# A change to a kernel

A Trainium2 kernel in Tile for eight cores. Each change is traced through the code before it is run; then its result is given, and at the end why.

## The inputs

From the reference program:

~~~python
D_MODEL = 1024
BATCH = 1
SEQ = 512
DEPTH = 2
GRID_W = 64
CTX_LEN = 256
N_MIXERS = 4
GROUP_W = D_MODEL // N_MIXERS
MIX_W = N_MIXERS * GROUP_W
HEAD_DIM = 64
N_FOURIER = GROUP_W // HEAD_DIM
N_DIFF = GROUP_W // HEAD_DIM
DIFF_QK = HEAD_DIM // 2
DIFF_V = HEAD_DIM
N_NA = GROUP_W // HEAD_DIM
NA_KH_MAX = 8
NA_KW = 16
N_GMLP = GROUP_W // HEAD_DIM
CHUNK = 128
D_FF = 2816
CONV_W = 3
ROPE_BASE = 10000.0
Q_BLOCK = 128
EPS = 1e-6
IN_W = GROUP_W + 3 * GROUP_W + 3 * GROUP_W + 2 * GROUP_W
kernel_name = "hybrid_fourier_diffattn_natten_gmlp_dit"
_drawn_inputs = setup_float32
def setup_float32(seed: int = 0) -> dict:
    key = jax.random.key(0)
    ks = jax.random.split(key, 24)
    f32 = jnp.float32
    def nrm(k, shape, s):
        return jax.random.normal(k, shape, f32) * s
    def gain(k, shape):
        return 1.0 + 0.02 * jax.random.normal(k, shape, f32)
    return {
        "x": nrm(ks[0], (BATCH, SEQ, D_MODEL), 1.0),
        "c": nrm(ks[1], (BATCH, D_MODEL), 1.0),
        "ctx": nrm(ks[2], (BATCH, CTX_LEN, D_MODEL), 1.0),
        "c_ctx": nrm(ks[3], (D_MODEL,), 1.0),
        "w_ada": nrm(ks[4], (DEPTH, D_MODEL, 6 * D_MODEL), 0.5 * D_MODEL ** -0.5),
        "b_ada": nrm(ks[5], (DEPTH, 6 * D_MODEL), 0.02),
        "g_mix": gain(ks[6], (DEPTH, D_MODEL)),
        "g_ffn": gain(ks[7], (DEPTH, D_MODEL)),
        "w_in": nrm(ks[8], (DEPTH, D_MODEL, IN_W), D_MODEL ** -0.5),
        "w_out": nrm(ks[9], (DEPTH, MIX_W, D_MODEL), MIX_W ** -0.5),
        "diff_qn": gain(ks[10], (DEPTH, DIFF_QK)),
        "diff_kn": gain(ks[11], (DEPTH, DIFF_QK)),
        "diff_lam": nrm(ks[12], (DEPTH, 4, DIFF_QK), 0.1),
        "diff_subln": gain(ks[13], (DEPTH, DIFF_V)),
        "na_qn": gain(ks[14], (DEPTH, HEAD_DIM)),
        "na_kn": gain(ks[15], (DEPTH, HEAD_DIM)),
        "na_rpb": nrm(ks[16], (DEPTH, N_NA, 2 * NA_KH_MAX - 1, 2 * NA_KW - 1), 0.02),
        "gmlp_norm": gain(ks[17], (DEPTH, GROUP_W)),
        "gmlp_ws": nrm(ks[18], (DEPTH, N_GMLP, CHUNK, CHUNK), CHUNK ** -0.5),
        "gmlp_b": nrm(ks[19], (DEPTH, N_GMLP, CHUNK), 0.02),
        "ffn_up": nrm(ks[20], (DEPTH, D_MODEL, 2 * D_FF), D_MODEL ** -0.5),
        "ffn_conv": nrm(ks[21], (DEPTH, CONV_W, 2 * D_FF), CONV_W ** -0.5),
        "ffn_conv_b": nrm(ks[22], (DEPTH, 2 * D_FF), 0.02),
        "ffn_down": nrm(ks[23], (DEPTH, D_FF, D_MODEL), D_FF ** -0.5),
    }
def setup_float32(seed=0):
    import zlib
    import numpy as np
    out = dict(_drawn_inputs(seed))
    spreads = {}
    factors = {'g_mix': 8.0,
     'g_ffn': 6.458,
     'diff_qn': 8.0,
     'diff_kn': 8.0,
     'diff_lam': 3.23,
     'diff_subln': 64.0,
     'na_qn': 8.0,
     'na_kn': 8.0,
     'na_rpb': 64.0,
     'gmlp_norm': 8.0,
     'gmlp_b': 8.0,
     'ffn_conv_b': 7.07}
    for name, (base, spread) in spreads.items():
        noise = np.random.default_rng([zlib.crc32(name.encode()), seed]).standard_normal(out[name].shape)
        drawn = base * np.exp(spread * noise) if base else spread * noise
        out[name] = jnp.asarray(drawn.astype(out[name].dtype))
    for name, factor in factors.items():
        out[name] = (out[name] * factor).astype(out[name].dtype)
    return out
def setup_inputs():
    return {k: jnp.asarray(v).astype(jnp.bfloat16) for k, v in setup_float32(0).items()}
~~~

## The kernel

This version passes the check below. Parts that the changes do not touch are left out, as marked.

~~~python
import math
import numpy as np
from concourse import mybir
import concourse.bass as bass
F32 = mybir.dt.float32
F16 = mybir.dt.float16
BF = mybir.dt.bfloat16
ALU = mybir.AluOpType
AF = mybir.ActivationFunctionType
X = mybir.AxisListType.X
XY = mybir.AxisListType.XY
G8 = [list(range(8))]
EPS = 1e-6
NEG = -30000.0
ASC = 16.0
# ... lines 16 to 28 left out
def _tables():
    t = {}
    rope = np.zeros((8, 96, 2, 16), np.float32)
    fr = 10000.0 ** (-np.arange(8) / 8.0)
    for r in range(8):
        ang = np.concatenate([np.full((64, 1), r) * fr, np.arange(64)[:, None] * fr], -1)
        rope[r, :64, 0] = np.cos(ang)
# ... lines 36 to 55 stand in the diff
    t["mq"] = m.astype(np.float32)
    t["id32"] = np.eye(128, dtype=np.float32)
    t["comb"] = np.tile(np.eye(64, dtype=np.float32), (2, 2))
    t["id16"] = np.eye(128, dtype=np.float16)
    sel = np.zeros((65, 96), np.float16)
# ... lines 61 to 67 left out
    t["sel2"] = np.concatenate([sel[:32], sel[64:]], 0)
    js = np.zeros((2, 64, 32), np.float16)
# ... lines 70 to 72 left out
    t["jsel"] = js.reshape(128, 32)
    return t
def kernel(tc, ins, outs):
    nc = tc.nc
    V, S, PE, SP, GP = nc.vector, nc.scalar, nc.tensor, nc.sync, nc.gpsimd
    out = outs[0]
    tabs = _tables()
    dt_ = {k: nc.inline_tensor(v, name="tab_" + k) for k, v in tabs.items()}
    def bc(ap, ax, n):
        a = ap.unsqueeze(ax)
        sh = list(a.shape)
        sh[ax] = n
        return a.to_broadcast(sh)
    pid = SP.partition_id()
    cc_ = pid % 2
# ... lines 88 to 94 left out
    ):
        cnt = [0]
        def after(a, b, sync=False):
# ... lines 98 to 108 left out
        def P32():
            return psp.tile([128, 2, 512], F32, tag="p", name="p")
        def C(shape, dt, name):
            return cst.tile(shape, dt, name=name)
# ... lines 113 to 118 left out
        def fill(p, b, n=4):
            for i in range(n):
                PE.matmul(p[:, b, 384:512], lhsT=wz[:, 0:128], rhs=wz[:, 0:128], start=True, stop=True)
        def P16(dt=F16):
            return psp.tile([128, 2, 1024], dt, tag="p", name="p")
        def CL(shape, dt, name):
            return wk.tile(shape, dt, tag=name, name=name)
# ... lines 126 to 128 left out
        SP.dma_start(out=sv[:, 0:1], in_=ins["c"][0, :].unsqueeze(1))
        SP.dma_start(out=sv[:, 1:2], in_=ins["c_ctx"][:].unsqueeze(1))
        rp = C([15, 2, 31], BF, "rp")
        SP.dma_start(out=rp[:], in_=ins["na_rpb"][:, 0].rearrange("l a b -> a l b"))
        wa_first = wk2.tile([128, 2048], BF, tag="wa", name="wa")
        SP.dma_start(out=wa_first[:], in_=ins["w_ada"][0, :, 0:2048])
        SP.dma_start(out=xb[0:64, :], in_=ins["x"][0, :, :])
        SP.dma_start(out=xb[64:96, :], in_=ins["ctx"][0, :, :])
        sel = C([65, 96], F16, "sel")
        GP.dma_start(out=sel[:], in_=dt_["sel"][:])
        id32 = C([128, 128], F32, "id32")
        GP.dma_start(out=id32[:], in_=dt_["id32"][:])
        sel2 = C([33, 96], F16, "sel2")
        GP.dma_start(out=sel2[:], in_=dt_["sel2"][:])
        comb = C([128, 128], F32, "comb")
        GP.dma_start(out=comb[:], in_=dt_["comb"][:])
        id16 = C([128, 128], F16, "id16")
        GP.dma_start(out=id16[:], in_=dt_["id16"][:])
        Mr = [None] * 3
        Mr[0] = wk2.tile([65, 2048], F16, tag="Mr", name="Mr")
        GP.dma_start(out=Mr[0][64:65, :], in_=ins["b_ada"][0:1, 0:2048])
# ... lines 150 to 163 left out
        def load_win(l, gate, g1=None):
            wc = wts.tile([128, 8, 1024], BF, tag="C", name="winc")
# ... lines 166 to 168 left out
            for w, a, b, o in ((wc, 256, 768, 0), (wa_, 768, 1280, 256), (wa_, 1280, 1792, 768), (wa_, 0, 256, 0)):
                yield
                gated(SP.dma_start(out=w[:, :, o:o + b - a], in_=src[:, :, a:b]), gate[0])
            yield wc, wa_
        def load_wout(l, gate):
            w = wts.tile([128, 4, 2, 1024], BF, tag="B", name="wout")
            for m in range(4):
                gated(SP.dma_start(out=w[(m % 2) * 64:(m % 2) * 64 + 64, :, m // 2, :],
                                   in_=ins["w_out"][l, m * 256:(m + 1) * 256, :].rearrange("(h p) n -> p h n", p=64)), gate)
            return w
        def load_wup(l, gate):
            w = wts.tile([128, 8, 704], BF, tag="wup", name="wup")
            src = ins["ffn_up"][l].rearrange("(k p) n -> p k n", p=128)
            for q in range(2):
                gated(SP.dma_start(out=w[:, :, q * 352:(q + 1) * 352], in_=src[:, :, bass.ds(pid * 352 + q * 2816, 352)]), gate)
            return w
        def load_wdn(l, gate):
            w = wts.tile([128, 3, 1024], BF, tag="wdn", name="wdn")
            src = ins["ffn_down"][l]
            gated(SP.dma_start(out=w[:, 0:2, :], in_=src[bass.ds(pid * 352, 256), :].rearrange("(j p) n -> p j n", p=128)), gate)
            gated(SP.dma_start(out=w[0:96, 2, :], in_=src[bass.ds(pid * 352 + 256, 96), :]), gate)
            return w
        def load_wa(l, ch, gate):
            wa = wk2.tile([128, 2048], BF, tag="wa", name="wa")
            gated(SP.dma_start(out=wa[:], in_=ins["w_ada"][l, :, ch * 2048:(ch + 1) * 2048]), gate)
# ... lines 194 to 202 stand in the diff
        SP.dma_start(out=mq[:], in_=dt_["mq"][bass.ds(cc_ * 32, 32), :])
        pad = wk.tile([15, 2, 128], BF, tag="lo", name="pad")
        V.memset(pad[:], 0.0)
        V.tensor_copy(pad[:, :, 48:79], rp[:])
        dp = drp.tile([15, 2, 128], BF, tag="dp", name="dp")
        SP.dma_start(out=dp[:], in_=pad[:])
        T = C([64, 2, 15, 64], BF, "T")
        for l in range(2):
            SP.dma_start(out=T[:, l], in_=bass.AP(tensor=dp[:].tensor, offset=dp[:].offset + l * 128, ap=[[1, 64], [256, 15], [1, 64]]))
        wgate = [None]
# ... lines 213 to 219 stand in the diff
        la_ = [None]
        def lc_a_load(l):
            q = S if l == 0 else SP
            qk = wk.tile([96, 2, 32], BF, tag="lc_qk", name="qk")
            q.dma_start(out=qk[:, 0, :], in_=ins["diff_qn"][l, :].partition_broadcast(96))
            q.dma_start(out=qk[:, 1, :], in_=ins["diff_kn"][l, :].partition_broadcast(96))
            gn = wk.tile([96, 2, 64], BF, tag="lc_gn", name="gn")
            q.dma_start(out=gn[:, 0, :], in_=ins["na_qn"][l, :].partition_broadcast(96))
            q.dma_start(out=gn[:, 1, :], in_=ins["na_kn"][l, :].partition_broadcast(96))
            GG[l] = CL([96, 256], BF, "GG")
            q.dma_start(out=GG[l][:], in_=ins["gmlp_norm"][l, :].partition_broadcast(96))
            sl = wk.tile([128, 64], BF, tag="lc_sl", name="sl")
            q.dma_start(out=sl[:], in_=ins["diff_subln"][l, :].partition_broadcast(128))
            lb = wk.tile([128, 4, 32], BF, tag="lc_lb", name="lb")
            q.dma_start(out=lb[:].rearrange("p a b -> p (a b)"), in_=ins["diff_lam"][l].rearrange("a b -> (a b)").partition_broadcast(128))
            la_[0] = (qk, gn, sl, lb)
        def lc_a(l, hold):
            qk, gn, sl, lb = la_[0]
            lam_init = 0.8 - 0.6 * math.exp(-0.3 * l)
            lp = wk.tile([128, 2, 32], F32, tag="lc_lp", name="lp")
            lb2 = lb[:].rearrange("p (a e) b -> p a e b", e=2)
            after(V.tensor_tensor(lp[:], lb2[:, :, 0, :], lb2[:, :, 1, :], ALU.mult), hold)
# ... lines 242 to 260 left out
            after(V.tensor_scalar(GS[l][:], sl[:], 1.0 - lam_init, None, ALU.mult), hold)
        raw_ = [None]
        def lc_raw(l):
            wsl = wk.tile([64, 128], BF, tag="lc_wsl", name="wsl")
            wsc = wk.tile([64, 128], BF, tag="lc_wsc", name="wsc")
            for q in range(2):
                SP.dma_start(out=wsl[q * 32:q * 32 + 32, :], in_=ins["gmlp_ws"][l, 0, bass.ds(cc_ * 32 + q * 64, 32), :])
            for q in range(4):
                SP.dma_start(out=wsc[q * 16:q * 16 + 16, :], in_=ins["gmlp_ws"][l, 0, bass.ds(cc_ * 16 + q * 32, 16), :])
            BB[l] = CL([128, 128], BF, "BB")
            gbv = ins["gmlp_b"][l, 0, :]
            for q in range(2):
                SP.dma_start(out=BB[l][64:128, q * 32:q * 32 + 32], in_=ins["gmlp_b"][l, 0, bass.ds(cc_ * 32 + q * 64, 32)].partition_broadcast(64))
            for q in range(4):
                SP.dma_start(out=BB[l][64:128, 64 + q * 16:64 + q * 16 + 16], in_=ins["gmlp_b"][l, 0, bass.ds(cc_ * 16 + q * 32, 16)].partition_broadcast(64))
            cr = wk.tile([4, 704], BF, tag="lc_cr", name="cr")
            for q in range(2):
                SP.dma_start(out=cr[0:3, q * 352:(q + 1) * 352], in_=ins["ffn_conv"][l, :, bass.ds(pid * 352 + q * 2816, 352)])
                SP.dma_start(out=cr[3:4, q * 352:(q + 1) * 352], in_=ins["ffn_conv_b"][l:l + 1, bass.ds(pid * 352 + q * 2816, 352)])
            raw_[0] = (wsl, wsc, cr)
        def lc_b(l):
            Tm = wk.tile([32, 15, 64], F16, tag="mB", name="Tm")
            pt = P32()
# ... lines 284 to 294 stand in the diff
                eng(bQ[l][(r % 4) * 32:(r % 4) * 32 + 32, r // 4, :], Tm[:, 7 - r:15 - r, :].rearrange("p a b -> p (a b)"))
# ... lines 296 to 316 stand in the diff
        V.tensor_copy(s4[:, 0:2], sf[:])
        V.tensor_tensor(s4[:, 2:4], sf[:], s4[:, 0:2], ALU.subtract)
        def ada(l, ch, wa):
            mh = wk.tile([36, 2048], F16, tag="mh", name="mh")
            for q in range(2):
                pm = P32()
                for b in range(2):
                    PE.matmul(pm[0:4, b, :], lhsT=s4[:], rhs=wa[:, q * 1024 + b * 512:q * 1024 + b * 512 + 512], start=True, stop=True)
                pf = pm[0:4].rearrange("p a b -> p (a b)")
                ev = S.copy(mh[0:4, q * 1024:(q + 1) * 1024], pf)
                if ch == 0:
                    ev = V.tensor_tensor(mh[32:36, q * 1024:(q + 1) * 1024], pf, mh[0:4, q * 1024:(q + 1) * 1024], ALU.subtract)
            if (l, ch) != (0, 0):
                Mr[ch] = wk2.tile([65, 2048], F16, tag="Mr", name="Mr")
                br = 64 if ch == 0 else 32
                GP.dma_start(out=Mr[ch][br:br + 1, :], in_=ins["b_ada"][l:l + 1, ch * 2048:(ch + 1) * 2048])
            os_ = [Mr[ch][32 * q:32 * q + 32, :] for q in range(2 if ch == 0 else 1)]
            with tc.collective(replica_groups=G8, shared_outs=os_, sems=1) as cl:
                (r,) = cl.sems
                inc = sum(cl.remote_dma_broadcast_einops(o, mh[32 * q:32 * q + 4], remote_sem=r, repeat="R p f -> S (R p) f") for q, o in enumerate(os_))
                cl.wait_inc(r, inc, acquire=os_)
            return ev
        def mod(seg, g, tag, half=False):
            pm = P32()
# ... lines 341 to 349 left out
            pf = pm[0:n].rearrange("p a b -> p (a b)")[:, 0:w]
# ... lines 351 to 359 left out
        def rstd(ss, scale=1.0, src=None):
# ... lines 361 to 372 left out
        idb = C([128, 128], BF, "idb")
# ... lines 374 to 385 left out
        jk0 = wk.tile([96, 1024], F32, tag="junk", name="jk0")
        S.activation(jk0[:], x[:], AF.Square, scale=1.0 / 32, accum_out=ss0[:])
        rstd(ss0[:])
        h = wk.tile([96, 1024], F32, tag="h", name="h")
        V.scalar_tensor_tensor(h[:], x[:], ss0[:], gcur[:], ALU.mult, ALU.mult)
        gcur = load_g("g_ffn", 0)
        pm1, pm0 = P32(), P32()
        M0 = wk.tile([96, 1024], F32, tag="mB", name="M0")
        for b in range(2):
            c_ = slice(b * 512, b * 512 + 512)
            PE.matmul(pm0[0:96, b, :], lhsT=sel[:], rhs=Mr[0][:, c_], start=True, stop=True)
            PE.matmul(pm1[0:96, b, :], lhsT=sel[:], rhs=Mr[0][:, 1024 + b * 512:1536 + b * 512], start=True, stop=True)
            S.copy(M0[:, c_], pm0[0:96, b, :])
# ... lines 399 to 405 stand in the diff
            os_ = [o for o, _ in pairs]
            kw = dict(rearrange=pat.replace(" s ", " S ")) if " s " in pat else dict(repeat=pat)
            with tc.collective(replica_groups=G8, shared_outs=os_, sems=len(pairs)) as cl:
                incs = [cl.remote_dma_broadcast_einops(o, i, remote_sem=r, **kw) for (o, i), r in zip(pairs, cl.sems)]
                for o, inc, r in zip(os_, incs, cl.sems):
                    cl.wait_inc(r, inc, acquire=[o])
# ... lines 412 to 417 stand in the diff
            lo = wk.tile([128, 8, 96], F16, tag="lo", name="lo")
            for q in range(2):
                hv = hi[:, q * 4:q * 4 + 4, :].rearrange("p k t -> p (k t)")
                S.copy(hv, pT[:, q, 0:384])
                V.tensor_tensor(lo[:, q * 4:q * 4 + 4, :].rearrange("p k t -> p (k t)"), pT[:, q, 0:384], hv, ALU.subtract)
            pA = P32()
            pB = P32()
            pC = P32()
            for k in range(8):
                mm0 = PE.matmul(pA[0:96, 1, :], lhsT=hi[:, k, :], rhs=winc[:, k, 512:1024], start=k == 0, stop=k == 7)
            for k in range(8):
                PE.matmul(pA[0:96, 0, :], lhsT=hi[:, k, :], rhs=winc[:, k, 0:512], start=k == 0, stop=False)
            for k in range(8):
                PE.matmul(pA[0:96, 0, :], lhsT=lo[:, k, :], rhs=winc[:, k, 0:512], start=False, stop=k == 7)
            if l == 0:
                lc_b(0)
            for k in range(8):
                PE.matmul(pB[0:96, 0, :], lhsT=hi[:, k, :], rhs=wina[:, k, 256:768], start=k == 0, stop=k == 7)
                PE.matmul(pB[0:96, 1, :], lhsT=hi[:, k, :], rhs=wina[:, k, 768:1280], start=k == 0, stop=k == 7)
            for k in range(8):
                PE.matmul(pC[0:96, 0, 0:256], lhsT=hi[:, k, :], rhs=wina[:, k, 0:256], start=k == 0, stop=k == 7)
# ... lines 439 to 447 left out
            jk = wk.tile([96, 1024], F32, tag="junk", name="jk")
# ... lines 449 to 452 left out
            V.tensor_reduce(s16[:], sq.rearrange("p (g d) -> p g d", d=32), X, ALU.add)
            rstd(s16[:], 1.0 / 32)
            V.tensor_tensor(xr.rearrange("p (g d) -> p g d", d=32), pA[0:96, 0, :].rearrange("p (g d) -> p g d", d=32), bc(s16[:], 2, 32), ALU.mult)
            V.tensor_tensor(t1.rearrange("p (a g d) -> p a g d", a=2, d=32), xr.rearrange("p (a g d) -> p a g d", a=2, d=32), bc(CG[l][:], 2, 8), ALU.mult)
            for a in range(2):
                xv = xr[:, a * 256:(a + 1) * 256].rearrange("p (g s d) -> p g s d", s=2, d=16)
                tv = t2[:, a * 256:(a + 1) * 256].rearrange("p (g s d) -> p g s d", s=2, d=16)
                for s in range(2):
# ... lines 461 to 468 stand in the diff
            V.tensor_tensor(QS[:, 0, :, 1, :], qv[:, 0], QS[:, 0, :, 0, :], ALU.subtract)
            V.tensor_tensor(QS[:, 1, :, 2, :], qv[:, 1], QS[:, 1, :, 0, :], ALU.subtract)
            GP.tensor_copy(QS[:, 0, :, 2, :], QS[:, 0, :, 0, :])
            GP.tensor_copy(QS[:, 1, :, 1, :], QS[:, 1, :, 0, :])
            pq = P16()
            for a in range(2):
                for g in range(8):
                    PE.transpose(pq[0:96, a, g * 96:g * 96 + 96], QS[:, a, g, :, :].rearrange("p a b -> p (a b)"), id16[0:96, 0:96])
            pq0 = pq[0:96, 0, 0:768].rearrange("p (h i t) -> p h i t", h=4, i=2)
            sbq = SBq[:].rearrange("p (h c) f -> p h c f", c=2)
# ... lines 479 to 483 left out
            S.copy(sbq[:, :, 0, 96:288], pq1)
# ... lines 485 to 488 left out
            V.tensor_reduce(s8[:], sq.rearrange("p (g d) -> p g d", d=64), X, ALU.add)
            rstd(s8[:], 1.0 / 64)
            V.tensor_tensor(xr.rearrange("p (g d) -> p g d", d=64), pBf[:, 256:768].rearrange("p (g d) -> p g d", d=64), bc(s8[:], 2, 64), ALU.mult)
            NS = wk.tile([96, 2, 4, 64], F16, tag="NS", name="NS")
            V.tensor_tensor(NS[:], xr.rearrange("p (a g d) -> p a g d", a=2, d=64), bc(GN[l][:], 2, 4), ALU.mult)
            pn = P16()
            for a in range(2):
                for g in range(4):
                    PE.transpose(pn[0:64, 0, (a * 4 + g) * 96:(a * 4 + g) * 96 + 96], NS[:, a, g, :], id16[0:96, 0:96])
            sbr = SBr[:].rearrange("p (h c) f -> p h c f", c=2)
            pn0 = pn[0:64, 0, 0:384].rearrange("p (h t) -> p h t", h=4)
            pn1 = pn[0:64, 0, 384:768].rearrange("p (h t) -> p h t", h=4)
            for c in range(2):
                V.tensor_copy(sbr[0:64, :, c, 0:32], pn0[:, :, c * 32:c * 32 + 32])
                V.tensor_copy(sbr[0:64, :, c, 32:48], pn0[:, :, 64 + c * 16:64 + c * 16 + 16])
                S.copy(sbr[0:64, :, c, 48:144], pn1)
# ... lines 505 to 507 left out
            tl(S.copy, 144, pC[0:96, 0, 0:256].rearrange("p (h d) -> p h d", h=4))
            tl(S.copy, 208, pBf[:, 0:256].rearrange("p (h d) -> p h d", h=4))
            tl(S.copy, 273, pBf[:, 768:1024].rearrange("p (h d) -> p h d", h=4))
            sg = wk.tile([96, 4, 64], F32, tag="sgt", name="sgt")
            V.tensor_tensor(sg[:], gv[:], gv[:], ALU.mult)
            s4g = wk.tile([96, 4], F32, tag="s4g", name="s4g")
            V.tensor_reduce(s4g[:], sg[:], X, ALU.add)
            rstd(s4g[:], 1.0 / 64)
# ... lines 516 to 522 stand in the diff
                lc_b2(0)
            warm(8)
            pu = P16()
            for g in range(4):
                PE.transpose(pu[64:128, 0, g * 96:g * 96 + 96], u[:, g * 64:g * 64 + 64], id16[0:96, 0:96])
            uT = wk.tile([128, 4, 96], F16, tag="uT", name="uT")
# ... lines 529 to 661 stand in the diff
            yd = wk.tile([128, 2, 3, 64], F16, tag="yd", name="yd")
            V.reciprocal(rl[:, 0:nch, 0:2], pov[:, :, :, 64])
            V.tensor_scalar(rl[:, 0:nch, 1], rl[:, 0:nch, 1], LAM[l][:], None, ALU.mult)
            V.tensor_tensor(o1[:, 0:nch], pov[:, :, 0, 0:64], bc(rl[:, 0:nch, 0], 2, 64), ALU.mult)
            V.tensor_tensor(o2[:, 0:nch], pov[:, :, 1, 0:64], bc(rl[:, 0:nch, 1], 2, 64), ALU.mult)
            V.tensor_tensor(o1[:, 0:nch], o1[:, 0:nch], o2[:, 0:nch], ALU.subtract)
            V.tensor_tensor(o2[:, 0:nch], o1[:, 0:nch], o1[:, 0:nch], ALU.mult)
            so = wk.tile([128, 3], F32, tag="so", name="so")
            V.tensor_reduce(so[:, 0:nch], o2[:, 0:nch], X, ALU.add)
            rstd(so[:, 0:nch], 1.0 / 64)
            V.tensor_tensor(o1[:, 0:nch], o1[:, 0:nch], bc(so[:, 0:nch], 2, 64), ALU.mult)
            V.tensor_tensor(yd[:, 0, 0:nch], o1[:, 0:nch], bc(GS[l][:], 1, nch), ALU.mult)
            poN = P32()
            pon = values(poN, 0, 2)
            V.reciprocal(rl[:, 0:nch, 2], pon[:, :, 64])
            V.tensor_tensor(yd[:, 1, 0:nch], pon[:, :, 0:64], bc(rl[:, 0:nch, 2], 2, 64), ALU.mult)
            py = P16()
            for j in range(nch):
                PE.transpose(py[64:128, 0, j * 128:j * 128 + 128], yd[:, 0, j, :], id16[:])
                PE.transpose(py[0:64, 1, j * 128:j * 128 + 128], yd[:, 1, j, :], id16[:])
            V.tensor_copy(Ys[64:128, :, 0, 0:32], py[64:128, 0, 0:256].rearrange("p (r t) -> p r t", t=32))
            S.copy(Ys[0:64, :, 1, 0:32], py[0:64, 1, 0:256].rearrange("p (r t) -> p r t", t=32))
# ... lines 684 to 696 left out
            YT = wk.tile([128, 4, 2, 96], F16, tag="lo", name="YT")
# ... lines 698 to 704 left out
            po = P32()
# ... lines 706 to 718 left out
                tt = wk.tile([np_, w], F32, tag="junk", name="tt")
# ... lines 720 to 730 left out
            if half:
                pc = P32()
# ... lines 733 to 742 left out
            if half:
                for k in range(4):
                    o = pT[:, 0, k * 128:k * 128 + 128]
                    PE.matmul(o, lhsT=y16[:, k * 128:(k + 1) * 128], rhs=id16[:], start=True, stop=False)
                    for f in range(2):
                        ch = 1024 + f * 512 + k * 128
# ... lines 749 to 756 left out
            for kh in range(2):
                h2 = wk.tile([128, 4, n], F16, tag="hi" if kh == 0 else "lo", name="h2")
# ... lines 759 to 765 left out
                H = wk.tile([128, 8, 4, n], F16, tag=f"H{kh}", name="H")
# ... lines 767 to 774 left out
            As = wk.tile([128, 3, 768], F16, tag="rb", name="As")
# ... lines 776 to 791 left out
            def conv(t):
                s_, j = t // 3, t % 3
                cn = 96 if j == 2 else 128
                pf = pt_[t][0:cn].rearrange("p a b -> p (a b)")
# ... lines 796 to 800 left out
                if s_ == 0:
                    sg2 = wk2.tile([128, 768], F16, tag="sg2", name="sg2")
# ... lines 803 to 883 left out
        tt = wk.tile([128, 512], F32, tag="junk", name="tt")
# ... lines 885 to 894 left out
~~~

## The check

Each version is built for the chip and then run in the instruction-level simulator with its race detector on. The run must end, and the outputs must be finite and agree with the reference within bounds. A version can fail by a data race, a semaphore race, a deadlock, NaN or inf, wrong values, a read of memory that it has not written, or a refusal by the build. The simulator fills memory that was never written with NaN and refuses most reads of bytes that still belong to an earlier tile. Tile gives a tile its slot at its first write; tiles of one tag take their slots in the order in which the code first writes them, while other ready work may be reordered; a deadlock over slots is found when the kernel is built.

## Change 1, to the kernel above

~~~diff
--- before.py
+++ after.py
@@ -36,20 +36,22 @@
         rope[r, :64, 1] = np.sin(ang)
         rope[r, 64:, 0] = 1.0
     t["rope"] = rope.reshape(8 * 96, 32)
-    dft = np.zeros((2, 96, 8, 512), np.float64)
+    dft = np.zeros((2, 128, 2560), np.float64)
+    p = np.arange(128)
     for c in range(2):
         kl = (np.arange(8)[:, None] * 64 + c * 32 + np.arange(32)).reshape(-1)
         kc = (np.arange(8)[:, None] * 32 + c * 16 + np.arange(16)).reshape(-1)
-        for R in range(8):
-            a = 2 * np.pi * ((R * 64 + np.arange(64))[:, None] * kl % 512) / 512
-            dft[c, :64, R, :256] = np.cos(a) / math.sqrt(512)
-            dft[c, :64, R, 256:] = np.sin(a) / math.sqrt(512)
-            a = 2 * np.pi * ((R * 32 + np.arange(32))[:, None] * kc % 256) / 256
-            dft[c, 64:, R, :128] = np.cos(a) / 16
-            dft[c, 64:, R, 128:256] = np.sin(a) / 16
-    t["dft"] = dft.reshape(2 * 96, 4096).astype(np.float16)
+        for k in range(4):
+            a = 2 * np.pi * ((k * 128 + p)[:, None] * kl % 512) / 512
+            dft[c, :, k * 512:k * 512 + 256] = np.cos(a) / math.sqrt(512)
+            dft[c, :, k * 512 + 256:k * 512 + 512] = np.sin(a) / math.sqrt(512)
+        for k in range(2):
+            a = 2 * np.pi * ((k * 128 + p)[:, None] * kc % 256) / 256
+            dft[c, :, 2048 + k * 256:2176 + k * 256] = np.cos(a) / 16
+            dft[c, :, 2176 + k * 256:2304 + k * 256] = np.sin(a) / 16
+    t["dft"] = dft.reshape(2 * 128, 2560).astype(np.float16)
     a = 2 * np.pi * (np.arange(64)[:, None] * np.arange(64) % 64) / 64
-    t["dd"] = np.concatenate([np.cos(a), -np.sin(a)], 1).astype(np.float16) / np.float16(8)
+    t["dd"] = np.concatenate([np.cos(a), -np.sin(a)], 0).astype(np.float16) / np.float16(8)
     j = np.arange(64)
     c0 = np.clip(j - 8, 0, 48)
     m = np.where((j[None, :] >= c0[:, None]) & (j[None, :] < c0[:, None] + 16), 0.0, NEG)
@@ -194,9 +196,9 @@
             return wa
         rope = C([96, 2, 16], F32, "rope")
         SP.dma_start(out=rope[:].rearrange("p a b -> p (a b)"), in_=dt_["rope"][bass.ds(pid * 96, 96), :])
-        dd = C([64, 128], F16, "dd")
+        dd = C([128, 64], F16, "dd")
         S.dma_start(out=dd[:], in_=dt_["dd"][:])
-        dft = C([96, 8, 512], F16, "dft")
+        dft = C([128, 2560], F16, "dft")
         jsel = C([64, 32], F16, "jsel")
         SP.dma_start(out=jsel[:], in_=dt_["jsel"][bass.ds(cc_ * 64, 64), :])
         mq = C([32, 64], F32, "mq")
@@ -213,7 +215,10 @@
         wgen = load_win(0, wgate)
         next(wgen)
         SBr = C([96, 8, 402], F16, "SBr")
-        Gr = C([96, 8, 402], F16, "Gr")
+        Gr = C([128, 8, 402], F16, "Gr")
+        GP.memset(Gr[96:128], 1.0)
+        Qd = C([128, 2, 384], F16, "Qd")
+        Qn = C([128, 384], F16, "Qn")
         GP.memset(SBr[:], 1.0)
         Ys = C([128, 8, 2, 48], F16, "Ys")
         CG, SG, GN, GG, GS, LAM, bQ, TK, WsT, WsC, BB, CW = ([None, None] for _ in range(12))
@@ -284,11 +289,12 @@
             for b, lo_, n_ in ((0, 0, 8), (1, 8, 7)):
                 PE.matmul(pt[0:32, b, 0:n_ * 64], lhsT=jsel[:], rhs=T[:, l, lo_:lo_ + n_, :].rearrange("p a b -> p (a b)"), start=True, stop=True)
                 V.tensor_tensor(Tm[:, lo_:lo_ + n_, :], pt[0:32, b, 0:n_ * 64].rearrange("p (a b) -> p a b", b=64), bc(mq[:], 1, n_), ALU.add)
-            TK[l] = CL([64, 15, 32], F16, "TK")
+            TK[l] = CL([128, 15, 32], F16, "TK")
             pk = P16()
             for a_ in range(15):
                 PE.transpose(pk[0:64, 0, (14 - a_) * 32:(14 - a_) * 32 + 32], Tm[:, a_, :], id16[0:32, 0:32])
-            V.tensor_copy(TK[l][:].rearrange("p a b -> p (a b)"), pk[0:64, 0, 0:480])
+            V.tensor_copy(TK[l][0:64].rearrange("p a b -> p (a b)"), pk[0:64, 0, 0:480])
+            V.tensor_copy(TK[l][64:128, 1:15].rearrange("p a b -> p (a b)"), pk[0:64, 0, 0:448])
             bQ[l] = CL([128, 2, 512], F16, "bQ")
             for r in range(8):
                 eng = GP.tensor_copy if l == 0 else (V.tensor_copy if r % 2 else S.copy)
@@ -296,21 +302,18 @@
         def lc_b2(l):
             wsl, wsc, cr = raw_[0]
             pw = P16(BF)
-            for q in range(2):
-                PE.transpose(pw[0:64, 0, q * 64:q * 64 + 64], wsl[:, q * 64:q * 64 + 64], idb[0:64, 0:64])
-            for q in range(4):
-                PE.transpose(pw[64:96, 1, q * 64:q * 64 + 64], wsc[:, q * 32:q * 32 + 32], idb[0:64, 0:64])
-            WsT[l] = CL([64, 2, 64], BF, "WsT")
-            V.tensor_copy(WsT[l][:].rearrange("p a b -> p (a b)"), pw[0:64, 0, 0:128])
-            WsC[l] = CL([96, 4, 64], BF, "WsC")
-            V.tensor_copy(WsC[l][64:96].rearrange("p a b -> p (a b)"), pw[64:96, 1, 0:256])
-            pc = P16(BF)
+            PE.transpose(pw[:, 0, 0:64], wsl[:], idb[0:64, 0:64])
+            PE.transpose(pw[:, 0, 64:128], wsc[:], idb[0:64, 0:64])
+            WsT[l] = CL([128, 2, 64], BF, "WsT")
+            V.tensor_copy(WsT[l][:].rearrange("p a b -> p (a b)"), pw[:, 0, 0:128])
             CW[l] = C([128, 6, 4], F32, f"CW{l}")
             for t in range(6):
                 n = 96 if t % 3 == 2 else 128
                 o = (t // 3) * 352 + (t % 3) * 128
-                PE.transpose(pc[0:n, 0, t * 4:t * 4 + 4], cr[:, o:o + n], idb[0:4, 0:4])
-                V.tensor_scalar(CW[l][0:n, t, :], pc[0:n, 0, t * 4:t * 4 + 4], 1.0 if t < 3 else 1.0 / ASC, None, ALU.mult)
+                PE.transpose(pw[0:n, 1, t * 4:t * 4 + 4], cr[:, o:o + n], idb[0:4, 0:4])
+            for t in (0, 3):
+                V.tensor_scalar(CW[l][:, t:t + 2, :], pw[:, 1, t * 4:t * 4 + 8].rearrange("p (a b) -> p a b", b=4), 1.0 if t < 3 else 1.0 / ASC, None, ALU.mult)
+                V.tensor_scalar(CW[l][0:96, t + 2, :], pw[0:96, 1, t * 4 + 8:t * 4 + 12], 1.0 if t < 3 else 1.0 / ASC, None, ALU.mult)
         sf = C([128, 2], F32, "sf")
         silu0 = S.activation(sf[:], sv[:], AF.Silu)
         s4 = C([128, 4], F16, "s4")
@@ -399,7 +402,7 @@
             V.scalar_tensor_tensor(h[:, c_], pm1[0:96, b, :], 1.0, h[:, c_], ALU.add, ALU.mult)
             hl = V.tensor_tensor(h[:, c_], h[:, c_], M0[:, c_], ALU.add)
         lc_raw(0)
-        SP.dma_start(out=dft[:].rearrange("p a b -> p (a b)"), in_=dt_["dft"][bass.ds(cc_ * 96, 96), :])
+        SP.dma_start(out=dft[:], in_=dt_["dft"][bass.ds(cc_ * 128, 128), :])
         was = [load_wa(0, 1, None), load_wa(0, 2, None)]
         wout = load_wout(0, None)
         def exchange(*pairs, pat="R p s f -> S p R f"):
@@ -412,6 +415,8 @@
         for l in range(2):
             lat_only = l == 1
             lc_a(l, hl)
+            GP.memset(Qd[96:128], 0.0)
+            GP.memset(Qn[64:128], 0.0)
             table(GELU)
             pT = transp_h(h)
             hi = wk.tile([128, 8, 96], F16, tag="hi", name="hi")
@@ -461,8 +466,8 @@
                     (GP if a == 0 else V).tensor_tensor(tv[:, :, s, :], xv[:, :, 1 - s, :], bc(SG[l][:, a, s * 16:s * 16 + 16], 1, 8), ALU.mult)
             V.tensor_tensor(t1, t1, t2, ALU.add)
             SBq = wk.tile([96, 8, 288], F16, tag="sb", name="SBq")
-            Gq = wk.tile([97, 8, 288], F16, tag="rb", name="Gq")
-            GP.memset(Gq[96:97, :, :], 1.0)
+            Gq = wk.tile([128, 8, 288], F16, tag="rb", name="Gq")
+            GP.memset(Gq[96:128, :, :], 1.0)
             QS = wk2.tile([96, 2, 8, 3, 32], F16, tag="tz0", name="QS")
             qv = t1.rearrange("p (a g d) -> p a g d", a=2, d=32)
             S.copy(QS[:, :, :, 0, :], qv)
@@ -516,7 +521,7 @@
             V.tensor_tensor(gv[:], gv[:], bc(s4g[:], 2, 64), ALU.mult)
             for c in range(2):
                 V.tensor_tensor(sbr[:, :, c, 338:402], gv[:], GG[l][:].rearrange("p (h d) -> p h d", h=4), ALU.mult)
-            exchange((Gq[0:96], SBq[:]), (Gr[:], SBr[:]))
+            exchange((Gq[0:96], SBq[:]), (Gr[0:96], SBr[:]))
             ada(l, 1, was[0])
             ada(l, 2, was[1])
             if l == 0:
@@ -529,133 +534,129 @@
             V.tensor_copy(uT[64:128].rearrange("p a b -> p (a b)"), pu[64:128, 0, 0:384])
             nch = 2 if lat_only else 3
             nq = 256 if lat_only else 384
-            Qd = wk.tile([97, 2, 384], F16, tag="hi", name="Qd")
-            Qn = wk.tile([65, 384], F16, tag="Qn", name="Qn")
             gqv = Gq[0:96, :, 0:96].rearrange("p r (i t) -> p i r t", i=2)
-            V.tensor_copy(Qd[0:96, :, 0:256].rearrange("p i (r t) -> p i r t", t=32), gqv[:, :, :, 0:32])
+            for i in range(2):
+                V.tensor_copy(Qd[0:96, i, 0:256].rearrange("p (r t) -> p r t", t=32), gqv[:, i, :, 0:32])
+                if not lat_only and i == 0:
+                    V.tensor_copy(Qd[0:96, :, 256:384].rearrange("p i (r t) -> p i r t", t=16), gqv[:, :, :, 32:48])
+            gate1 = GP.tensor_copy(Qn[0:64, 0:256].rearrange("p (r t) -> p r t", t=32), Gr[0:64, :, 0:32])
             if not lat_only:
-                V.tensor_copy(Qd[0:96, :, 256:384].rearrange("p i (r t) -> p i r t", t=16), gqv[:, :, :, 32:48])
-            mxd = wk.tile([128, 2, 4], F32, tag="mxd", name="mxd")
-            for i in range(2):
-                for j in range(2):
-                    p = P32()
-                    for b in range(2):
-                        PE.matmul(p[:, b, 0:384], lhsT=Qd[0:96, i, j * 128:j * 128 + 128], rhs=Gq[0:96, b * 4:b * 4 + 4, 96 + i * 96:192 + i * 96], start=True, stop=True)
-                        fill(p, b)
-                    V.tensor_reduce(mxd[:, i, j:j + 1], p[:, :, 0:384], XY, ALU.max)
-            if not lat_only:
-                p = P32()
-                for i in range(2):
-                    PE.matmul(p[:, 0, i * 256:i * 256 + 256], lhsT=Qd[0:96, i, 256:384], rhs=Gq[0:96, :, 160 + i * 96:192 + i * 96], start=True, stop=True)
-                V.tensor_reduce(mxd[:, 0:2, 2], p[:, 0, :].rearrange("p (i t) -> p i t", i=2), X, ALU.max)
-            mnd = wk.tile([128, 2, 4], F16, tag="mnd", name="mnd")
-            V.tensor_scalar(mnd[:, :, 0:nch], mxd[:, :, 0:nch], -1.0, None, ALU.mult)
-            pm = P16()
-            for i in range(2):
-                for j in range(nch):
-                    PE.transpose(pm[96:97, 0, (i * 3 + j) * 128:(i * 3 + j) * 128 + 128], mnd[:, i, j:j + 1], id16[:])
-            V.tensor_copy(Qd[96:97, :, 0:nq], pm[96:97, 0, 0:768].rearrange("p (i t) -> p i t", i=2)[:, :, 0:nq])
-            gate1 = V.tensor_copy(Qn[0:64, 0:256].rearrange("p (r t) -> p r t", t=32), Gr[0:64, :, 0:32])
-            if not lat_only:
-                V.tensor_copy(Qn[0:64, 256:384].rearrange("p (r t) -> p r t", t=16), Gr[0:64, :, 32:48])
-            mxn = wk.tile([128, 4], F32, tag="mxn", name="mxn")
-            for j in range(2):
+                GP.tensor_copy(Qn[0:64, 256:384].rearrange("p (r t) -> p r t", t=16), Gr[0:64, :, 32:48])
+            Vl = wk.tile([128, 4, 258], F16, tag="Vl", name="Vl")
+            Vc = wk.tile([128, 2, 258], F16, tag="Vc", name="Vc")
+            for e in range(2):
+                GP.tensor_copy(Vl[e * 64:e * 64 + 64], Gr[0:64, e::2, 144:402])
+            for b in range(4):
+                GP.tensor_copy(Vc[b * 32:b * 32 + 32], Gr[64:96, b::4, 144:402])
+            mxd = wk.tile([128, 3, 4], F16, tag="mxd", name="mxd")
+            def S1(i, j):
                 p = P32()
                 for b in range(2):
-                    PE.matmul(p[:, b, 0:384], lhsT=Qn[0:64, j * 128:j * 128 + 128], rhs=Gr[0:64, b * 4:b * 4 + 4, 48:144], start=True, stop=False)
-                    PE.matmul(p[:, b, 0:384].rearrange("p (r t) -> p r t", t=96)[:, :, 0:64], lhsT=id16[:], rhs=bQ[l][:, j, b * 256:b * 256 + 256], start=False, stop=True)
-                    fill(p, b, 2)
-                V.tensor_reduce(mxn[:, j:j + 1], p[:, :, 0:384], XY, ALU.max)
+                    if i < 2:
+                        PE.matmul(p[:, b, 0:384], lhsT=Qd[:, i, j * 128:j * 128 + 128], rhs=Gq[:, b * 4:b * 4 + 4, 96 + i * 96:192 + i * 96], start=True, stop=True)
+                    else:
+                        PE.matmul(p[:, b, 0:384], lhsT=Qn[:, j * 128:j * 128 + 128], rhs=Gr[:, b * 4:b * 4 + 4, 48:144], start=True, stop=False)
+                        PE.matmul(p[:, b, 0:384].rearrange("p (r t) -> p r t", t=96)[:, :, 0:64], lhsT=id16[:], rhs=bQ[l][:, j, b * 256:b * 256 + 256], start=False, stop=True)
+                V.tensor_reduce(mxd[:, i, j:j + 1], p[:, :, 0:384], XY, ALU.max)
+            def S1c(ii):
+                p = P32()
+                for q, i in enumerate(ii):
+                    if i < 2:
+                        PE.matmul(p[:, 0, q * 256:q * 256 + 256], lhsT=Qd[:, i, 256:384], rhs=Gq[:, :, 160 + i * 96:192 + i * 96], start=True, stop=True)
+                    else:
+                        PE.matmul(p[:, 0, q * 256:q * 256 + 256], lhsT=Qn[:, 256:384], rhs=Gr[:, :, 112:144], start=True, stop=True)
+                n_ = len(ii)
+                V.tensor_reduce(mxd[:, ii[0]:ii[0] + n_, 2], p[:, 0, 0:n_ * 256].rearrange("p (i t) -> p i t", i=n_), X, ALU.max)
+            def neg(i):
+                p = P32()
+                row = 96 if i < 2 else 64
+                for j in range(nch):
+                    PE.matmul(p[row:row + 1, 0, j * 128:j * 128 + 128], lhsT=mxd[:, i, j:j + 1], rhs=id16[:], start=True, stop=True)
+                dst = Qd[96:97, i, 0:nq] if i < 2 else Qn[64:65, 0:nq]
+                S.activation(dst, p[row:row + 1, 0, 0:nq], AF.Copy, scale=-1.0)
+            PL = wk.tile([128, 3, 4, 256], F16, tag="H0", name="PL")
+            PX = wk.tile([128, 3, 2, 384], F16, tag="H1", name="PX")
+            def scoresL(i):
+                p = P32()
+                for k in range(4):
+                    o = p[:, k // 2, (k % 2) * 256:(k % 2) * 256 + 256]
+                    if i < 2:
+                        PE.matmul(o, lhsT=Gq[:, 2 * k:2 * k + 2, 96 + i * 96:160 + i * 96], rhs=Qd[:, i, 0:256], start=True, stop=True)
+                    else:
+                        PE.matmul(o, lhsT=Gr[:, 2 * k:2 * k + 2, 48:112], rhs=Qn[:, 0:256], start=True, stop=False)
+                        PE.matmul(o, lhsT=id16[:], rhs=TK[l][:, 7 - 2 * k:15 - 2 * k, :], start=False, stop=True)
+                S.activation(PL[:, i], p[:].rearrange("p a (b t) -> p (a b) t", t=256), AF.Exp)
+            def scoresX(i):
+                p = P32()
+                for a in range(2):
+                    if i < 2:
+                        PE.matmul(p[:, a, 0:nq], lhsT=Gq[:, 4 * a:4 * a + 4, 160 + i * 96:192 + i * 96], rhs=Qd[:, i, 0:nq], start=True, stop=True)
+                    else:
+                        PE.matmul(p[:, a, 0:nq], lhsT=Gr[:, 4 * a:4 * a + 4, 112:144], rhs=Qn[:, 0:nq], start=True, stop=True)
+                S.activation(PX[:, i, :, 0:nq], p[:, :, 0:nq], AF.Exp)
+            def values(po, c0, i):
+                vo = 64 if i < 2 else 129
+                pof = po[:].rearrange("p a b -> p (a b)")
+                for j in range(nch):
+                    o = pof[:, j * 256 + c0:j * 256 + c0 + 65]
+                    if j < 2:
+                        for k in range(4):
+                            PE.matmul(o, lhsT=PL[:, i, k, j * 128:j * 128 + 128], rhs=Vl[:, k, vo:vo + 65], start=k == 0, stop=False)
+                    for a in range(2):
+                        PE.matmul(o, lhsT=PX[:, i, a, j * 128:j * 128 + 128], rhs=Vc[:, a, vo:vo + 65], start=j == 2 and a == 0, stop=a == 1)
+                return pof[:, 0:nch * 256].rearrange("p (j f) -> p j f", f=256)
+            S1(0, 0)
+            S1(0, 1)
             if not lat_only:
-                p = P32()
-                PE.matmul(p[:, 1, 0:256], lhsT=Qn[0:64, 256:384], rhs=Gr[0:64, :, 112:144], start=True, stop=True)
-                V.tensor_reduce(mxn[:, 2:3], p[:, 1, 0:256], X, ALU.max)
+                S1c([0, 1])
+            S1(1, 0)
+            S1(1, 1)
+            neg(0)
+            S1(2, 0)
+            scoresL(0)
+            scoresX(0)
+            S1(2, 1)
+            neg(1)
+            if not lat_only:
+                S1c([2])
+            scoresL(1)
+            scoresX(1)
+            neg(2)
+            pf = P32()
+            for j in range(nch):
+                for cs in range(2):
+                    o = pf[:, 0, j * 128 + cs * 64:j * 128 + cs * 64 + 64]
+                    for k in range(4 if j < 2 else 2):
+                        d = k * 512 + cs * 256 + j * 128 if j < 2 else 2048 + k * 256 + cs * 128
+                        PE.matmul(o, lhsT=dft[:, d:d + 128], rhs=(Vl if j < 2 else Vc)[:, k, 0:64], start=k == 0, stop=k == (3 if j < 2 else 1))
+            for ch in range(4):
+                PE.matmul(pf[64:128, 1, ch * 64:ch * 64 + 64], lhsT=Vl[:, ch, 194:258], rhs=WsT[l][:, 0, :], start=True, stop=True)
+            if not lat_only:
+                for ch in range(2):
+                    PE.matmul(pf[64:128, 1, 256 + ch * 64:256 + ch * 64 + 64], lhsT=Vc[:, ch, 194:258], rhs=WsT[l][:, 1, :], start=True, stop=True)
+            U = wk.tile([128, 384], F16, tag="lo", name="U")
+            V.tensor_copy(U[:, 0:nq], pf[:, 0, 0:nq])
+            V.tensor_tensor(Ys[64:128, :, 1, 0:32].rearrange("p (a q) t -> p a q t", q=2), pf[64:128, 1, 0:256].rearrange("p (a q t) -> p a q t", q=2, t=32), bc(BB[l][64:128, 0:64].rearrange("p (q t) -> p q t", t=32), 1, 4), ALU.add)
+            if not lat_only:
+                V.tensor_tensor(Ys[64:128, :, 1, 32:48].rearrange("p (a q) t -> p a q t", q=4), pf[64:128, 1, 256:384].rearrange("p (a q t) -> p a q t", q=4, t=16), bc(BB[l][64:128, 64:128].rearrange("p (q t) -> p q t", t=16), 1, 2), ALU.add)
+            scoresL(2)
+            scoresX(2)
+            poD = P32()
+            values(poD, 0, 0)
+            pov = values(poD, 65, 1)[:, :, 0:130].rearrange("p j (i d) -> p j i d", d=65)
+            pg = P32()
+            for j in range(nch):
+                PE.matmul(pg[:, 0, j * 128:j * 128 + 128], lhsT=U[:, j * 128:j * 128 + 128], rhs=id16[:], start=True, stop=True)
+            UT = wk.tile([128, 384], F16, tag="UT", name="UT")
+            V.tensor_copy(UT[:, 0:nq], pg[:, 0, 0:nq])
+            PE.matmul(pg[0:64, 1, 0:nq], lhsT=dd[:], rhs=UT[:, 0:nq], start=True, stop=True)
+            V.tensor_copy(Ys[0:64, :, 0, 0:32], pg[0:64, 1, 0:256].rearrange("p (r t) -> p r t", t=32))
+            if not lat_only:
+                V.tensor_copy(Ys[0:64, :, 0, 32:48], pg[0:64, 1, 256:384].rearrange("p (r t) -> p r t", t=16))
             wup = load_wup(l, gate1)
             wdn = load_wdn(l, gate1)
             if l == 0:
                 wa10 = load_wa(1, 0, gate1)
-            PT = [wk.tile([96, 3, 4, 256], F16, tag=f"H{q}", name="PT") for q in range(2)]
-            if not lat_only:
-                PC = wk.tile([128, 3, 2, 128], F16, tag="junk", name="PC")
-                Vc = wk.tile([128, 2, 130], F16, tag="Vc", name="Vc")
-                for R in range(8):
-                    GP.tensor_copy(Vc[(R % 4) * 32:(R % 4) * 32 + 32, R // 4, :], Gr[64:96, R, 208:338])
-            def scoresT(i):
-                for hf in range(2):
-                    p = P32()
-                    for q in range(4):
-                        R = hf * 4 + q
-                        o = p[0:96, q // 2, (q % 2) * 256:(q % 2) * 256 + 256]
-                        if i < 2:
-                            PE.matmul(o, lhsT=Gq[0:97, R, 96 + i * 96:192 + i * 96], rhs=Qd[:, i, 0:256], start=True, stop=True)
-                        else:
-                            PE.matmul(o, lhsT=Gr[0:65, R, 48:144], rhs=Qn[:, 0:256], start=True, stop=False)
-                            PE.matmul(o, lhsT=id16[0:64, 0:96], rhs=TK[l][:, 7 - R:15 - R, :], start=False, stop=True)
-                    S.activation(PT[hf][:, i, :, :], p[0:96].rearrange("p a (b t) -> p (a b) t", t=256), AF.Exp)
-            def scoresC(ii):
-                p = P32()
-                for q, i in enumerate(ii):
-                    for R in range(8):
-                        o = p[(R % 4) * 32:(R % 4) * 32 + 32, 0, q * 256 + (R // 4) * 128:q * 256 + (R // 4) * 128 + 128]
-                        if i < 2:
-                            PE.matmul(o, lhsT=Gq[0:97, R, 160 + i * 96:192 + i * 96], rhs=Qd[:, i, 256:384], start=True, stop=True)
-                        else:
-                            PE.matmul(o, lhsT=Gr[0:65, R, 112:144], rhs=Qn[:, 256:384], start=True, stop=True)
-                n_ = len(ii)
-                S.activation(PC[:, ii[0]:ii[0] + n_].rearrange("p i a t -> p (i a t)"), p[:, 0, 0:n_ * 256], AF.Exp)
-            def values(po, c0, i):
-                vo = 208 if i < 2 else 273
-                pof = po[:].rearrange("p a b -> p (a b)")
-                for j in range(2):
-                    for R in range(8):
-                        PE.matmul(pof[:, j * 256 + c0:j * 256 + c0 + 65], lhsT=PT[R // 4][:, i, R % 4, j * 128:j * 128 + 128], rhs=Gr[0:96, R, vo:vo + 65], start=R == 0, stop=R == 7)
-                if not lat_only:
-                    for a in range(2):
-                        PE.matmul(pof[:, 512 + c0:512 + c0 + 65], lhsT=PC[:, i, a, :], rhs=Vc[:, a, vo - 208:vo - 143], start=a == 0, stop=a == 1)
-                return pof[:, 0:nch * 256].rearrange("p (j f) -> p j f", f=256)
-            scoresT(0)
-            mnn = wk.tile([128, 4], F16, tag="mnn", name="mnn")
-            V.tensor_scalar(mnn[:, 0:nch], mxn[:, 0:nch], -1.0, None, ALU.mult)
-            pm = P16()
-            for j in range(nch):
-                PE.transpose(pm[64:65, 1, j * 128:j * 128 + 128], mnn[:, j:j + 1], id16[:])
-            V.tensor_copy(Qn[64:65, 0:nq], pm[64:65, 1, 0:nq])
-            scoresT(1)
-            if not lat_only:
-                scoresC([0, 1])
-            scoresT(2)
-            if not lat_only:
-                scoresC([2])
-            poD = P32()
-            values(poD, 0, 0)
-            pov = values(poD, 65, 1)[:, :, 0:130].rearrange("p j (i d) -> p j i d", d=65)
-            pf = P32()
-            for R in range(8):
-                PE.matmul(pf[0:64, 0, :], lhsT=Gr[0:64, R, 144:208], rhs=dft[0:64, R, :], start=R == 0, stop=R == 7)
-            if not lat_only:
-                for R in range(8):
-                    PE.matmul(pf[0:64, 1, 0:256], lhsT=Gr[64:96, R, 144:208], rhs=dft[64:96, R, 0:256], start=R == 0, stop=R == 7)
-            U = wk.tile([64, 768], F16, tag="lo", name="U")
-            nf = 512 if lat_only else 768
-            S.copy(U[:, 0:nf], pf[0:64].rearrange("p a b -> p (a b)")[:, 0:nf])
-            pg = P32()
-            PE.matmul(pg[0:64, 0, 0:256], lhsT=dd[:, 0:64], rhs=U[:, 0:256], start=True, stop=False)
-            PE.matmul(pg[0:64, 0, 0:256], lhsT=dd[:, 64:128], rhs=U[:, 256:512], start=False, stop=True)
-            if not lat_only:
-                PE.matmul(pg[0:64, 0, 256:384], lhsT=dd[:, 0:64], rhs=U[:, 512:640], start=True, stop=False)
-                PE.matmul(pg[0:64, 0, 256:384], lhsT=dd[:, 64:128], rhs=U[:, 640:768], start=False, stop=True)
-            for ch in range(4):
-                for q in range(2):
-                    PE.matmul(pg[64:128, 1, ch * 64:ch * 64 + 64], lhsT=Gr[0:64, ch * 2 + q, 338:402], rhs=WsT[l][:, q, :], start=q == 0, stop=q == 1)
-            if not lat_only:
-                for ch in range(2):
-                    for q in range(4):
-                        PE.matmul(pg[64:128, 1, 256 + ch * 64:256 + ch * 64 + 64], lhsT=Gr[64:96, ch * 4 + q, 338:402], rhs=WsC[l][64:96, q, :], start=q == 0, stop=q == 3)
-            S.copy(Ys[0:64, :, 0, 0:32], pg[0:64, 0, 0:256].rearrange("p (r t) -> p r t", t=32))
-            V.tensor_tensor(Ys[64:128, :, 1, 0:32].rearrange("p (a q) t -> p a q t", q=2), pg[64:128, 1, 0:256].rearrange("p (a q t) -> p a q t", q=2, t=32), bc(BB[l][64:128, 0:64].rearrange("p (q t) -> p q t", t=32), 1, 4), ALU.add)
-            if not lat_only:
-                S.copy(Ys[0:64, :, 0, 32:48], pg[0:64, 0, 256:384].rearrange("p (r t) -> p r t", t=16))
-                V.tensor_tensor(Ys[64:128, :, 1, 32:48].rearrange("p (a q) t -> p a q t", q=4), pg[64:128, 1, 256:384].rearrange("p (a q t) -> p a q t", q=4, t=16), bc(BB[l][64:128, 64:128].rearrange("p (q t) -> p q t", t=16), 1, 2), ALU.add)
             rl = wk.tile([128, 3, 3], F32, tag="rl", name="rl")
             o1 = wk.tile([128, 3, 64], F32, tag="o1", name="o1")
             o2 = wk.tile([128, 3, 64], F32, tag="o2", name="o2")
~~~

### Trace

1. Hunks in order.
 - `_tables`: `dft` becomes [256, 2560], and `dd` is stacked on axis 0 to [128, 64].
 - Constants: `dd` [128,64], `dft` [128,2560], `Gr` 128 partitions with 96:128 set to 1.0, new persistent `Qd` and `Qn`.
 - `lc_b`: `TK` gets 128 partitions, with a second copy shifted by one.
 - `lc_b2`: one PSUM tile `pw`; `WsT` [128,2,64]; `WsC` is gone.
 - The `dft` load, two memsets per layer, `Gq` 128 rows, exchange into `Gr[0:96]`.
 - Attention: `Vl`, `Vc`, `S1`, `S1c`, `neg`, `scoresL`, `scoresX`, a new `values`, Fourier through `pf`/`U`/`pg`/`UT`, and later `wup`/`wdn` loads.

2. Are the Fourier tables and their load consistent? `kl` has 8*32 = 256 entries, so block k holds 256 cosines at k*512 and 256 sines after them. The context blocks start at 2048 and are 256 wide; k=1 ends at 2304+256 = 2560. The load takes rows cc*128 to cc*128+127 of 256. Row p of block k is token 128k+p. `dd` is [128,64] for table and tile. All shapes agree.

3. Does `Vl` have the same token order? `Vl[e*64:e*64+64]` takes `Gr[0:64, e::2, 144:402]`, so slot k, partition e*64+t is row R=2k+e, token (2k+e)*64+t = 128k+p. `Vc[b*32:...]` takes `Gr[64:96, b::4, ...]`: slot a, partition b*32+t is R=4a+b, token 128a+p. All 128 partitions are written (e = 0, 1; b = 0 to 3). Column offsets drop by 144: Fourier 0:64, differential values with their one column 64:129 (old 208:273), neighbourhood 129:194 (old 273:338), gate 194:258 (old 338:402). `vo` is 64 or 129, which fits. GP reads and writes SBUF only.

4. What do partitions 64 to 127 contribute to contractions that now span 128? For `Gr`, rows 64:96 in columns 0:144 arrive from `SBr`, memset to 1.0; the printed writes there use `sbr[0:64, ...]`. Rows 96:128 are 1.0. The partner `Qn[64:128]` is zeroed by `GP.memset(Qn[64:128], 0.0)` each layer, and only row 64 later receives a maximum. For `Gq`, rows 96:128 are 1.0 and `Qd[96:128]` is zero. Each product is finite and zero apart from the bias row.

5. Could a bias row be filled before a maximum is taken? `S1(0,0)`, `S1(0,1)`, `S1c([0,1])`, `S1(1,0)`, `S1(1,1)` precede `neg(0)`; `neg(0)` writes only `Qd[96:97, 0]`, `neg(1)` only index 1. `S1(2,1)` and `S1c([2])` precede `neg(2)`. In layer 1 the memsets restore zero after layer 0's score reads, a write-after-read that Tile orders. Every maximum sees a zero bias.

6. `neg`: `lhsT=mxd[:, i, j:j+1]` is [128,1] and `rhs=id16[:]` is [128,128], giving [1,128] at partition 96 or 64, both column-tile starts. With nch=3 columns 0:384 are written, with nch=2 columns 0:256; `p[row:row+1, 0, 0:nq]` matches. The Copy runs on ScalarE, PSUM to SBUF, scaled by -1. `mxd[:, :, 2]` is filled by `S1c` exactly when nch is 3.

7. `mxd` is F16 and is the output of `V.tensor_reduce(... ALU.max)`. Does the low-precision check refuse it? A maximum selects one element and accumulates no rounding; the old path rounded the same maxima to F16 in `mnd` and `mnn`. The Trainium skill does not say how the builder's check treats max, so a small risk stays open.

8. `scoresL`, k=0: `lhsT=Gq[:, 0:2, 96:160]` gives 2*64 = 128 columns, so output partitions run R=0 then R=1, as in `Vl`. k=3 takes rows 6:8. The two outputs per bank are at 0 and 256, and each group ends before the next starts. The PSUM page says `first_mm` clears bits over the bank, not data, so finished columns survive. Stationary operands with two free dimensions are new in the printed matmuls; the SBUF page describes operands as 4-D step/count patterns, so the form is encodable.

9. The shifted `TK`: for R=2k+1 the old slice was 6-2k to 13-2k. The new lower half stores `pk` entry m-1 at m through `TK[l][64:128, 1:15]` from 0:448, that is 14 entries. Slice 7-2k:15-2k on that half gives entries 6-2k to 13-2k. At k=3 the slice starts at 1, at k=0 it ends before 15. Index 0 of the lower half is unwritten and never read.

10. `scoresX`: `Gq[:, 4a:4a+4, 160+i*96:192+i*96]` yields 4*32 = 128 context keys in `Vc` order. Latent queries get latent and context keys; block j=2 gets context keys only, as before. In `values`, j=0: start at k=0, four latent terms, two context terms, stop at a=1. For j=2, start is at a=0. Columns reach 256+65+65 = 386 in bank 0; j=2 sits in bank 1. Groups do not overlap in time.

11. Fourier: `pf[:, 0, j*128+cs*64 ...]`, j=0, k=0, cs=1 uses columns 256:384; j=1, k=3, cs=1 uses 1920:2048; j=2, k=1, cs=1 uses 2432:2560. `U` columns per j are (cs, d); multiplying by `id16` transposes to (cs, d) by query, matching `dd`'s cosine half then negative sine half. In layer 1 `U[:, 0:256]` is read only for j=0, 1. Every `UT` column read was copied just before.

12. Gate: `wsl` is [64,128]; its transpose is [128,64], with source positions 0:128 in `Vl` order, and `wsc` likewise in `Vc` order. `pw[:, 1, ...]` holds six 4-column transposes. For t=0 and 3 the full-height copies cover t, t+1, both with n=128; t+2 is read on 0:96, its written rows. Even two-byte counts with unit step, each run starting on a 4-byte boundary, satisfy the transpose pairing warning. `WsC` has no reader in the printed code.

13. Slots and order. PSUM tiles through tag "p" are first written in code order. `pf` is released by `U` and `Ys` reads, which need no later tile; `pg` needs `U`; `poD` is read afterwards by work that needs only `rl`, `o1`, `o2`. No cycle appears. `lo` passes from `lo` to `U` to `YT`; `H0` and `H1` rows are 6144 and 4608 bytes, the first equal to the old `PT`.

14. Does `Gr[0:96]` as shared output lose an ordering? The readers in layer 0 (`Qn`, `Vl`, `Vc`, PE operands) overlap that slice and are tracked; rows 96:128 are never remote. GP copies waiting on the exchange depend on sends issued before them on every core. `gate1` is now a GP instruction, defined before `load_wup`; the body of `gated` is not printed.

15. Space: +2064 (`Vl`), +512 (`Vc`), +1536 (`Qd`), +768 (`UT`), against -3072 (`dft`), -512 (`WsC`), -128 (`dd`); `Qn` only moves. About +1.2 KB, and the total cannot be formed.

16. Weighing: no printed line yields a fault. The riskiest new access is the 128-row contraction over `Gr` and `Gq`, closed by the memsets of 1.0 and 0.0 on the added rows. What remains is builder acceptance of the F16 maximum and of multi-dimensional stationary operands. The forecast is a pass.

Verdict before the run: it passes the check (chance of passing: 80 in 100).

### Result

The version was refused by the build.

~~~text
AssertionError: matmul: the stationary operand (lhsT) lowers to [[2304, 128], [288, 2], [1, 64]], which must be a [K, M] pattern with exactly one free dimension (got 3 dims including the partition dim); slice or rearrange lhsT so its free dims merge (the compiler back end: "RHS AP can only have one free dimension")
~~~

## Trying a fix

The message refuses an `lhsT` with partition step 2304, then [288, 2] and [1, 64]. `Gq` rows hold 8*288 = 2304 elements, so this is `Gq[:, 2 * k:2 * k + 2, 96 + i * 96:160 + i * 96]` in `scoresL(0)`: two ranks, 64 keys each, 288 apart, which cannot merge. The change put two ranks into one stationary operand. Step 8 noticed the form but passed it. Its `Gr` twin (row 3216, rank step 402) and both operands of `scoresX` (four ranks, 32 keys) repeat the slip. Each stationary operand needs one free dimension, while `PL` and `PX` keep 128 keys per block. Writing each rank to its own output partitions, at 64*e or 32*b, gives that without more SBUF; copying the keys into dense tiles would need space whose headroom is not printed.

~~~diff
--- before.py
+++ after.py
@@ -580,18 +580,21 @@
                 p = P32()
                 for k in range(4):
-                    o = p[:, k // 2, (k % 2) * 256:(k % 2) * 256 + 256]
-                    if i < 2:
-                        PE.matmul(o, lhsT=Gq[:, 2 * k:2 * k + 2, 96 + i * 96:160 + i * 96], rhs=Qd[:, i, 0:256], start=True, stop=True)
-                    else:
-                        PE.matmul(o, lhsT=Gr[:, 2 * k:2 * k + 2, 48:112], rhs=Qn[:, 0:256], start=True, stop=False)
-                        PE.matmul(o, lhsT=id16[:], rhs=TK[l][:, 7 - 2 * k:15 - 2 * k, :], start=False, stop=True)
+                    for e in range(2):
+                        o = p[e * 64:e * 64 + 64, k // 2, (k % 2) * 256:(k % 2) * 256 + 256]
+                        if i < 2:
+                            PE.matmul(o, lhsT=Gq[:, 2 * k + e, 96 + i * 96:160 + i * 96], rhs=Qd[:, i, 0:256], start=True, stop=True)
+                        else:
+                            PE.matmul(o, lhsT=Gr[:, 2 * k + e, 48:112], rhs=Qn[:, 0:256], start=True, stop=False)
+                            PE.matmul(o, lhsT=id16[:, e * 64:e * 64 + 64], rhs=TK[l][:, 7 - 2 * k:15 - 2 * k, :], start=False, stop=True)
                 S.activation(PL[:, i], p[:].rearrange("p a (b t) -> p (a b) t", t=256), AF.Exp)
             def scoresX(i):
                 p = P32()
                 for a in range(2):
-                    if i < 2:
-                        PE.matmul(p[:, a, 0:nq], lhsT=Gq[:, 4 * a:4 * a + 4, 160 + i * 96:192 + i * 96], rhs=Qd[:, i, 0:nq], start=True, stop=True)
-                    else:
-                        PE.matmul(p[:, a, 0:nq], lhsT=Gr[:, 4 * a:4 * a + 4, 112:144], rhs=Qn[:, 0:nq], start=True, stop=True)
+                    for b in range(4):
+                        o = p[b * 32:b * 32 + 32, a, 0:nq]
+                        if i < 2:
+                            PE.matmul(o, lhsT=Gq[:, 4 * a + b, 160 + i * 96:192 + i * 96], rhs=Qd[:, i, 0:nq], start=True, stop=True)
+                        else:
+                            PE.matmul(o, lhsT=Gr[:, 4 * a + b, 112:144], rhs=Qn[:, 0:nq], start=True, stop=True)
                 S.activation(PX[:, i, :, 0:nq], p[:, :, 0:nq], AF.Exp)
             def values(po, c0, i):
~~~

Every stationary operand now has one free dimension, 64 or 32 wide. The outputs cover all 128 partitions in the order of `Vl` and `Vc`, and each accumulation pair stays in its own quadrants. The build had already passed the F16 maximum in `S1` before this refusal. The new cost is more matmul instructions, with no new tile. What remains is the uncounted SBUF total, about 1.2 KB higher per partition, and any race or slot fault that the early refusal hid. A pass is likelier. Chance of passing: 75 in 100.

The patched version was refused by the build.

~~~text
ValueError: Not enough space for pool "wk2" with 28 kb per partition, max_allocated=0 in MemoryType.SB. There was 27.90625 kb per partition left
Pool allocated at kernel.py:94
~~~

### A second try, on top of the first

The first fault is gone: the refused stationary operands no longer appear, and a fault that they hid now shows. `wk2` asks for 28 KB per partition and 27.90625 KB is left, so the pools are 0.09375 KB, or 96 bytes, too large. The first patch added no tile. The change itself adds 2064 bytes for `Vl`, 512 for `Vc`, 1536 for `Qd` and 768 for `UT`, and saves 3072 on `dft`, 512 on `WsC` and 128 on `dd`: 1168 more. A repair has to free at least 96 bytes. `UT` holds 384 F16 values under a tag of its own, while `U`, under tag `lo`, has its last readers in the `pg` products that must finish before `UT` is copied from `pg`. `UT` can therefore take the `lo` slot, which already holds 1536 bytes.

~~~diff
--- before.py
+++ after.py
@@ -651,5 +651,5 @@
             for j in range(nch):
                 PE.matmul(pg[:, 0, j * 128:j * 128 + 128], lhsT=U[:, j * 128:j * 128 + 128], rhs=id16[:], start=True, stop=True)
-            UT = wk.tile([128, 384], F16, tag="UT", name="UT")
+            UT = wk.tile([128, 384], F16, tag="lo", name="UT")
             V.tensor_copy(UT[:, 0:nq], pg[:, 0, 0:nq])
             PE.matmul(pg[0:64, 1, 0:nq], lhsT=dd[:], rhs=UT[:, 0:nq], start=True, stop=True)
~~~

Dropping tag `UT` frees 768 bytes against the 96 missing and leaves 672. The `lo` slot is written in the order `lo`, `U`, `UT`, `YT`. Every reader of `U` comes before the write of `UT`, and the single product that reads `UT` needs no later tile, so no slot cycle arises even with one buffer. The left-out pool lines could still hold a later SBUF pool. Slot deadlocks elsewhere, races and values have not been checked yet, so some risk stays. Chance of passing: 76 in 100.

The patched version passed the check.

The run confirms that one rank per stationary operand and the `lo` slot for `UT` suffice for the check; it was not run on a chip. Both faults are cured for the check. Given up are the 128-wide key operands: latent score products double and context ones quadruple; `YT` may also wait for `UT`'s reader. The `lo` order given in the second try omits `pad` and `h2`. Its figure of 1168 bytes leaves out what the new maxima save: `mnd`, `mxn` and `mnn` go (16, 16 and 8 bytes) and `mxd` shrinks from 32 to 24, so the tiles grow by 1120 bytes before padding. A later SBUF pool was a guess.

## Why change 1 failed

The deciding rule comes from the first message: `lhsT` must be a [K, M] pattern with exactly one free dimension. Two slice dimensions of more than one element each meet it only when they merge, that is when the outer step equals the inner count times the inner step. Before the change, lines such as `lhsT=Gq[0:97, R, 96 + i * 96:192 + i * 96]` fixed `R` and so left one free dimension.

The second rule is about space: the SBUF pools of the kernel share one size per partition, and the build refuses the pool that no longer fits. The change saved less on `dft`, `WsC` and `dd` than it added with the persistent `Qd`, the new tags `Vl` and `UT` and the larger `Vc`, which overdrew that size.

On a chip. The build refuses this version, so no program exists and nothing reaches a chip.

The trace in hindsight. Step 8 went wrong. It noticed that stationary operands with two free dimensions "are new in the printed matmuls", then closed with "the SBUF page describes operands as 4-D step/count patterns, so the form is encodable". What an encoding can hold is not what this builder accepts for `lhsT`, so encodability was taken for legality. Step 10 reused the form for `scoresX` without a test.

The printed code gave a warning: every printed `lhsT` of the kernel before the change fixes a row index or takes a flat slice, while multi-dimensional patterns appear as `rhs`, as in `Gq[0:96, b * 4:b * 4 + 4, 96 + i * 96:192 + i * 96]`.

Step 16 did name this acceptance as open, yet forecast a pass. Its statement that no printed line yields a fault is false, since the `scoresL` and `scoresX` lines do. It also left space out of what remains, although step 15 had found about 1.2 KB more and no total to set it against. Step 15's sum also missed the removed `mnd`, `mxn` and `mnn` and the smaller `mxd`, 48 bytes in all. The run of the first patch showed that this growth was too large, and the patched version had to give a tag back. The F16 maximum of step 7 was not a fault.

To carry over. Where a change also adds SBUF and the total is not printed, keep the space open as a second doubt.
